# A change to a kernel

A Trainium2 kernel in Tile. Each change is traced through the code before it is run; then its result is given, and at the end why.

## The inputs

From the reference program:

~~~python
D_MODEL = 1024
BATCH = 1
SEQ = 512
DEPTH = 1
N_META = 16
ATTN_HEADS = 4
ATTN_DK = 64
ATTN_DV = 2 * ATTN_DK
ATTN_WIDTH = ATTN_HEADS * ATTN_DV
CONV_WIDTH = D_MODEL - ATTN_WIDTH
CONV_K = 3
MIX_WIDTH = ATTN_WIDTH + CONV_WIDTH
Q_COLS = ATTN_HEADS * 2 * ATTN_DK
K_COLS = Q_COLS
V_COLS = ATTN_WIDTH
IN_COLS = Q_COLS + K_COLS + V_COLS + 3 * CONV_WIDTH
Q_BLOCK = 128
REL_BUCKETS = 32
REL_MAX_DIST = 128
PEER_HEADS = 8
PEER_NKEYS = 128
PEER_N = PEER_NKEYS * PEER_NKEYS
PEER_DQ = 256
PEER_TOPK = 16
PEER_CHUNK = 256
DEEPNORM_ALPHA = (2 * DEPTH) ** 0.25
DEEPNORM_BETA = (8 * DEPTH) ** -0.25
LN_EPS = 1e-5
RMS_EPS = 1e-5
NEG_BIG = -1e30
kernel_name = "hymba_diffattn_shortconv_peer_deepnorm"
_first_inputs = setup_inputs
_narrow_inputs = setup_inputs
~~~

The reference program's inputs, by name, type and shape:

~~~text
x: float32 [1, 512, 1024]
meta_tokens: float32 [16, 1024]
ln_in_g: float32 [1024]
ln_in_b: float32 [1024]
rel_bias: float32 [32, 4]
w_in: float32 [1, 1024, 3072]
conv_w: float32 [1, 3, 512]
lambda_q1: float32 [1, 64]
lambda_k1: float32 [1, 64]
lambda_q2: float32 [1, 64]
lambda_k2: float32 [1, 64]
subln_g: float32 [1, 128]
w_out: float32 [1, 1024, 1024]
ln1_g: float32 [1, 1024]
ln1_b: float32 [1, 1024]
peer_w_q: float32 [1, 1024, 2048]
peer_sub_keys: float32 [1, 8, 2, 128, 128]
peer_u: float32 [1, 16384, 1024]
peer_v: float32 [1, 16384, 1024]
ln2_g: float32 [1, 1024]
ln2_b: float32 [1, 1024]
~~~

## The kernel

This version passes the check below. Parts that the changes do not touch are left out, as marked.

~~~python
import math
from contextlib import ExitStack
import numpy as np
import concourse.bass as bass
import concourse.tile as tile
from concourse import mybir
F32 = mybir.dt.float32
F16 = mybir.dt.float16
I32 = mybir.dt.int32
U32 = mybir.dt.uint32
AF = mybir.ActivationFunctionType
OP = mybir.AluOpType
AX = mybir.AxisListType
P = 128
D = 1024
KT = D // P
NM = 16
T = 512
NT = T // P
L = NM + T
H = 4
DK = 64
PH = 8
NK = 128
K = 16
ALPHA = 2.0 ** 0.25
EPS = 1e-5
NEG = -1e30
LAM0 = 0.8 - 0.6 * math.exp(0.0)
WS = 256.0
GS = 64.0
RW = 655
NB = 32
DT = 3
TD = DT * P
CT = 32
TB = 8
LAG = 3
LATE = 4
GG = 4
NSP = 36
NR = 20
SIDE = 3.1
def _bcast(ap, n):
    return bass.AP(tensor=ap.tensor, offset=ap.offset, ap=[[0, P], [1, n]])
def build(tc, A, out):
    nc = tc.nc
    V, S, G, PE, SY = nc.vector, nc.scalar, nc.gpsimd, nc.tensor, nc.sync
    PSUM, DRAM = bass.MemoryType.PSUM, bass.MemoryType.DRAM
    st = ExitStack()
    per = st.enter_context(tc.tile_pool(name="per", bufs=1))
    small = st.enter_context(tc.tile_pool(name="small", bufs=4))
    dram = st.enter_context(tc.tile_pool(name="dram", bufs=1, space=DRAM))
    psA = st.enter_context(tc.tile_pool(name="psA", bufs=2, space=PSUM))
    ps_ = st.enter_context(ExitStack())
    psB = ps_.enter_context(tc.tile_pool(name="psB", bufs=6, space=PSUM))
    def bank(dt=F32):
        return psB.tile([P, 512 if dt == F32 else 1024], dt, name="b" if dt == F32 else "bh", tag="b")
    def bankA():
        return psA.tile([P, 512], F32, name="pa")
    x1 = [per.tile([P, D], F32, name=f"x1_{i}") for i in range(NT)]
    tTh = per.tile([P, KT, L], F16, name="tTh")
    tTl = per.tile([P, KT, L], F16, name="tTl")
    ident = per.tile([P, P], F16, name="ident")
    mhalf = per.tile([P, 1], F32, name="mhalf")
    V.memset(mhalf, -0.5)
    def rstd(var, n, eps):
        ve = small.tile([P, 1], F32, name="ve")
        y = small.tile([P, 1], F32, name="ry")
        t = small.tile([P, 1], F32, name="rt")
        V.tensor_scalar(ve[:n], var, eps, None, op0=OP.add)
        G.tensor_tensor(y[:n], ve[:n], mhalf[:n], op=OP.pow)
        V.scalar_tensor_tensor(t[:n], y[:n], y[:n], ve[:n], op0=OP.mult, op1=OP.mult)
        V.tensor_scalar(t[:n], t[:n], -0.5, 1.5, op0=OP.mult, op1=OP.add)
        V.tensor_tensor(y[:n], y[:n], t[:n], op=OP.mult)
        return y
    def layer_norm(x, n, g, b, pool_add, act_norm=False, halves=None):
        stt = small.tile([P, 2, 6], F32, name="bst")
        mv = small.tile([P, 2], F32, name="bmv")
        for c in range(2):
            V.bn_stats(stt[:n, c, :], x[:n, c * 512:(c + 1) * 512])
        V.bn_aggr(mv[:n], stt[:n])
        r = rstd(mv[:n, 1:2], n, EPS)
        if halves:
            for c in range(2):
                cs = slice(c * 512, c * 512 + 512)
                y = x[:n, cs]
                V.tensor_scalar(y, y, mv[:n, 0:1], r[:n], op0=OP.subtract, op1=OP.mult)
                V.tensor_tensor(y, y, g[:n, cs], op=OP.mult)
                V.tensor_tensor(y, y, b[:n, cs], op=OP.add)
                halves(cs)
            return
        if act_norm:
            mr = small.tile([P, 1], F32, name="mr")
            V.scalar_tensor_tensor(mr[:n], mv[:n, 0:1], -1.0, r[:n], op0=OP.mult, op1=OP.mult)
            S.activation(x[:n], x[:n], AF.Identity, bias=mr[:n], scale=r[:n])
        else:
            V.tensor_scalar(x[:n], x[:n], mv[:n, 0:1], r[:n], op0=OP.subtract, op1=OP.mult)
        V.tensor_tensor(x[:n], x[:n], g[:n], op=OP.mult)
        (G if pool_add else V).tensor_tensor(x[:n], x[:n], b[:n], op=OP.add)
    def split(hi, lo, src, scale):
        S.activation(hi, src, AF.Copy, scale=scale)
        V.scalar_tensor_tensor(lo, src, scale, hi, op0=OP.mult, op1=OP.subtract)
    def split_pool(hi, lo, src, scale):
        S.activation(src, src, AF.Copy, scale=scale)
        S.activation(hi, src, AF.Copy)
        G.tensor_tensor(lo, src, hi, op=OP.subtract)
    rw = ExitStack()
    wst = rw.enter_context(tc.tile_pool(name="wst", bufs=3, side="right"))
    def split_rows(x, n, pool, lo_eng):
        xh = pool.tile([P, D], F16, name="xh")
        xl = pool.tile([P, D], F16, name="xl")
        S.activation(xh[:n], x[:n], AF.Copy)
        lo_eng.tensor_tensor(xl[:n], x[:n], xh[:n], op=OP.subtract)
        return xh, xl
    def rows_to_T(xs, n, c0, dve=False):
        for s, d in zip(xs, (tTh, tTl)):
            p = bank(F16).rearrange("p (k t) -> p k t", k=KT)
            for k in range(KT):
                PE.transpose(p[:, k, :n], s[:n, k * P:(k + 1) * P], ident[:n, :n])
            (S.copy if d is tTh and not dve else V.tensor_copy)(d[:, :, c0:c0 + n], p[:, :, :n])
    def load_w(src, nb, pool=False):
        wh = wst.tile([P, KT, 512], F16, name="wh")
        wl = wst.tile([P, KT, 512], F16, name="wl")
        for j in range(4):
            w = wst.tile([P, 2, 512], F32, name="w", bufs=4)
            s = slice(j * 2, j * 2 + 2)
            SY.dma_start(w, src[nb, :, s, :])
            (split_pool if pool else split)(wh[:, s, :], wl[:, s, :], w, WS)
        return wh, wl
    def mm3(o, lh, ll, rh, rl, nk, first=True, last=True):
        n = 0
        for k in range(nk):
            for a, b in ((lh, rh), (lh, rl), (ll, rh)):
                m = PE.matmul(o, a(k), b(k), start=first and n == 0, stop=last and n == 3 * nk - 1)
                n += 1
        return m
    def top16(o, oi, x, tmp):
        V.max(o[:, 0:8], x)
        V.max_index(oi[:, 0:8], o[:, 0:8], x)
        V.match_replace(out=tmp, in_to_replace=o[:, 0:8], in_values=x, imm_value=-3.0e38)
        V.max(o[:, 8:16], tmp)
        V.max_index(oi[:, 8:16], o[:, 8:16], tmp)
    with ExitStack() as s1:
        q = s1.enter_context(tc.tile_pool(name="q", bufs=1))
        lnv = [q.tile([P, D], F32, name=f"lnv{j}") for j in range(2)]
        xm = q.tile([NM, D], F32, name="xm", tag="gc")
        SY.dma_start(x1[0], A["x"][0:P, :])
        SY.dma_start(lnv[0], _bcast(A["ln_in_g"], D))
        SY.dma_start(lnv[1], _bcast(A["ln_in_b"], D))
        SY.dma_start(ident, A["ident"])
        SY.dma_start(x1[1], A["x"][P:2 * P, :])
        bias = [q.tile([P, L], F32, name=f"bias{h}") for h in range(H)]
        lam = q.tile([P, 1], F32, name="lam")
        ld = q.tile([P, 2], F32, name="ld")
        sg = q.tile([P, P], F32, name="sg")
        cw = q.tile([P, 4, 3], F32, name="cw")
        wk = s1.enter_context(tc.tile_pool(name="wk", bufs=2))
        lv = wk.tile([P, 4, DK], F32, name="lv", tag="y", bufs=1)
        qh = q.tile([P, H, T], F16, name="qh")
        ql = q.tile([P, H, T], F16, name="ql")
        kh = q.tile([P, H, L], F16, name="kh")
        kl = q.tile([P, H, L], F16, name="kl")
        vh = q.tile([P, NT, T], F16, name="vh")
        vl = q.tile([P, NT, T], F16, name="vl")
        vmh = q.tile([NM, T], F16, name="vmh")
        vml = q.tile([NM, T], F16, name="vml")
        mixh = q.tile([P, KT, T], F16, name="mixh")
        mixl = q.tile([P, KT, T], F16, name="mixl")
        gc = q.tile([P, 4, 2 + T], F32, name="gc", tag="gc")
        def projT(w, c, r0, r1):
            p = bank()
            cs = slice(c * P, (c + 1) * P)
            mm3(p[:, :r1 - r0], lambda k: w[0][:, k, cs], lambda k: w[1][:, k, cs],
                lambda k: tTh[:, k, r0:r1], lambda k: tTl[:, k, r0:r1], KT)
            return p[:, :r1 - r0]
        W = {}
        def tile_v(i):
            n = NM if i < 0 else P
            r0 = 0 if i < 0 else NM + i * P
            x = xm if i < 0 else x1[i]
            if i == 0:
                xh = wk.tile([P, D], F16, name="xh")
                xl = wk.tile([P, D], F16, name="xl")
                def half(cs):
                    S.activation(xh[:, cs], x[:, cs], AF.Copy)
                    V.tensor_tensor(xl[:, cs], x[:, cs], xh[:, cs], op=OP.subtract)
                layer_norm(x, n, *lnv, pool_add=False, halves=half)
                rows_to_T((xh, xl), n, r0)
            else:
                layer_norm(x, n, *lnv, pool_add=i > 1, act_norm=i > 0)
                rows_to_T(split_rows(x, n, wk, G if i > 1 else V), n, r0)
            if "v" not in W:
                W["v"] = load_w(A["w_in"], 2)
                SY.dma_start(xm, A["meta_tokens"])
                for k in range(2, NT):
                    SY.dma_start(x1[k], A["x"][k * P:(k + 1) * P, :])
            wv = W["v"]
            p = bank()
            mm3(p[:n], lambda k: tTh[:, k, r0:r0 + n], lambda k: tTl[:, k, r0:r0 + n],
                lambda k: wv[0][:, k, :], lambda k: wv[1][:, k, :], KT)
            if i < 0:
                split(vmh, vml, p[:n], 1.0 / WS)
            else:
                split(vh[:, i, :], vl[:, i, :], p[:n], 1.0 / WS)
        for i in (0, 1, 2, 3, -1):
            tile_v(i)
        wkk = load_w(A["w_in"], 1)
        oh = wk.tile([NB + 1, RW], F32, name="bkt", tag="lg")
        SY.dma_start(oh, A["bucket"])
        rb = wk.tile([NB + 1, H], F32, name="rb", bufs=1)
        V.memset(rb[NB:NB + 1, :], NEG)
        SY.dma_start(rb[:NB, :], A["rel_bias"])
        row = wk.tile([H, RW], F32, name="row", tag="lg")
        for c0, c1 in ((0, 512), (512, RW)):
            p = bank()
            PE.matmul(p[:H, :c1 - c0], rb, oh[:, c0:c1], start=True, stop=True)
            S.copy(row[:, c0:c1], p[:H, :c1 - c0])
        drow = dram.tile([H, RW], F32, name="drow")
        scr = dram.tile([H, P, RW], F32, name="scr")
        S.dma_start(drow, row)
        dr, sk = drow[:, :], scr[:, :, :]
        G.dma_start(scr, bass.AP(tensor=dr.tensor, offset=dr.offset, ap=[[RW, H], [0, P], [1, RW]]))
        for h in range(H):
            G.dma_start(bias[h], bass.AP(tensor=sk.tensor, offset=sk.offset + h * P * RW + 127,
                                         ap=[[RW - 1, P], [1, L]]))
        for j, n in enumerate(("lambda_q1", "lambda_k1", "lambda_q2", "lambda_k2")):
            SY.dma_start(lv[:, j, :], _bcast(A[n], DK))
        SY.dma_start(sg, _bcast(A["subln_g"], P))
        SY.dma_start(cw, A["conv_w"])
        wq_ = load_w(A["w_in"], 0)
        for h in range(H):
            split(kh[:, h, :NM], kl[:, h, :NM], projT(wkk, h, 0, NM), 1.0 / WS)
            split(kh[:, h, NM:], kl[:, h, NM:], projT(wkk, h, NM, L), 1.0 / WS)
        SY.dma_start(lnv[0], _bcast(A["ln1_g"], D))
        SY.dma_start(lnv[1], _bcast(A["ln1_b"], D))
        for i in range(NT):
            S.activation(x1[i], x1[i], AF.Copy, scale=ALPHA)
        for j in range(2):
            V.scalar_tensor_tensor(lv[:, 2 * j, :], lv[:, 2 * j, :], 1.0, lv[:, 2 * j + 1, :],
                                   op0=OP.mult, op1=OP.mult, accum_out=ld[:, j:j + 1])
        S.activation(ld, ld, AF.Exp)
        V.tensor_tensor(lam, ld[:, 0:1], ld[:, 1:2], op=OP.subtract)
        V.tensor_scalar(lam, lam, LAM0, None, op0=OP.add)
        V.tensor_scalar(sg, sg, 1.0 - LAM0, None, op0=OP.mult)
        for h in range(H):
            split(qh[:, h, :], ql[:, h, :], projT(wq_, h, NM, L), 1.0 / WS)
        def conv_gc(c):
            if c == 0:
                W["gc"] = load_w(A["w_in"], 4, pool=True)
            S.activation(gc[:, c, :2], projT(W["gc"], c, NM - 2, NM), AF.Copy, scale=1.0 / WS)
            S.activation(gc[:, c, 2:], projT(W["gc"], c, NM, L), AF.Copy, scale=1.0 / WS)
        def conv_z(c):
            if c == 0:
                W["z"] = load_w(A["w_in"], 5, pool=True)
            for s, r0, r1 in ((slice(0, 2), NM - 2, NM), (slice(2, 2 + T), NM, L)):
                V.scalar_tensor_tensor(gc[:, c, s], projT(W["z"], c, r0, r1), 1.0 / WS, gc[:, c, s],
                                       op0=OP.mult, op1=OP.mult)
        def conv_gb(c):
            if c == 0:
                W["gb"] = load_w(A["w_in"], 3, pool=True)
            y = wk.tile([P, T], F32, name="y", bufs=1)
            V.tensor_scalar(y, gc[:, c, 2:], cw[:, c, 2:3], None, op0=OP.mult)
            V.scalar_tensor_tensor(y, gc[:, c, 1:1 + T], cw[:, c, 1:2], y, op0=OP.mult, op1=OP.add)
            V.scalar_tensor_tensor(y, gc[:, c, :T], cw[:, c, 0:1], y, op0=OP.mult, op1=OP.add)
            V.scalar_tensor_tensor(y, projT(W["gb"], c, NM, L), 1.0 / WS, y, op0=OP.mult, op1=OP.mult)
            S.activation(mixh[:, 4 + c, :], y, AF.Copy)
            V.tensor_tensor(mixl[:, 4 + c, :], y, mixh[:, 4 + c, :], op=OP.subtract)
        def out_proj(i, nb):
            for b in range(2):
                if ("wo", b) not in W:
                    W["wo", b] = load_w(A["w_out"], b, pool=True)
            p = bank()
            w = W["wo", nb]
            ts = slice(i * P, (i + 1) * P)
            mm3(p, lambda k: mixh[:, k, ts], lambda k: mixl[:, k, ts],
                lambda k: w[0][:, k, :], lambda k: w[1][:, k, :], KT)
            c = slice(nb * 512, nb * 512 + 512)
            V.scalar_tensor_tensor(x1[i][:, c], p, 1.0 / WS, x1[i][:, c], op0=OP.mult, op1=OP.add)
            if nb == 1:
                last = i >= 2
                layer_norm(x1[i], P, *lnv, pool_add=not last, act_norm=not last)
                W["x", i] = split_rows(x1[i], P, wk, V if last else G)
        def out_T(i):
            rows_to_T(W["x", i], P, NM + i * P, dve=i == NT - 1)
            if i:
                S.activation(x1[i], x1[i], AF.Copy, scale=ALPHA)
        pp_, pt_, o_ = {}, {}, {}
        def att_a(i, h):
            c0 = 384 - P * i
            w = NM + P * (i + 1)
            lg = wk.tile([P, 2, L], F32, name="lg")
            qs = slice(i * P, (i + 1) * P)
            for m in range(2):
                r = slice(m * DK, (m + 1) * DK)
                for f0 in range(0, w, 512):
                    f1 = min(w, f0 + 512)
                    p = bankA()
                    mm3(p[:, :f1 - f0], lambda k: qh[r, h, qs], lambda k: ql[r, h, qs],
                        lambda k: kh[r, h, f0:f1], lambda k: kl[r, h, f0:f1], 1)
                    V.scalar_tensor_tensor(lg[:, m, f0:f1], p[:, :f1 - f0], DK ** -0.5,
                                           bias[h][:, c0 + f0:c0 + f1], op0=OP.mult, op1=OP.add)
            nm = small.tile([P, 2], F32, name="nm")
            z = small.tile([P, 2], F32, name="z")
            V.tensor_reduce(nm, lg[:, :, :w], axis=AX.X, op=OP.max, negate=True)
            for m in range(2):
                S.activation(lg[:, m, :w], lg[:, m, :w], AF.Exp, bias=nm[:, m:m + 1],
                             accum_out=z[:, m:m + 1])
            ph = wk.tile([P, 2, L], F16, name="ph", bufs=3)
            pl = wk.tile([P, 2, L], F16, name="pl")
            S.activation(ph[:, :, :w], lg[:, :, :w], AF.Copy)
            G.tensor_tensor(pl[:, :, :w], lg[:, :, :w], ph[:, :, :w], op=OP.subtract)
            pp_[i, h] = ph, pl, z
        def att_t(i, h):
            nb = i + 1
            ph, pl, z = pp_.pop((i, h))
            pT = wk.tile([P, 2, 2, NT, P], F16, name="pT")
            pTm = wk.tile([NM, 2, 2, P], F16, name="pTm")
            tm = bank(F16).rearrange("p (a m t) -> p a m t", a=4, m=2)
            for a, s in enumerate((ph, pl)):
                t = bank(F16).rearrange("p (m b t) -> p m b t", m=2, b=4)
                for m in range(2):
                    PE.transpose(tm[:NM, a, m, :], s[:, m, :NM], ident)
                    for b in range(nb):
                        PE.transpose(t[:, m, b, :], s[:, m, NM + b * P:NM + (b + 1) * P], ident)
                (S.copy if a == 0 else V.tensor_copy)(pT[:, a, :, :nb, :], t[:, :, :nb, :])
            S.copy(pTm, tm[:NM, :2])
            pt_[i, h] = pT, pTm, z
        def att_b(i, h):
            nb = i + 1
            pT, pTm, z = pt_.pop((i, h))
            po = bank()
            hs = slice(h * P, (h + 1) * P)
            for m in range(2):
                o = po[:, m * P:(m + 1) * P]
                mm3(o, lambda k: pTm[:, 0, m, :], lambda k: pTm[:, 1, m, :],
                    lambda k: vmh[:, hs], lambda k: vml[:, hs], 1, last=False)
                mm3(o, lambda k: pT[:, 0, m, k, :], lambda k: pT[:, 1, m, k, :],
                    lambda k: vh[:, k, hs], lambda k: vl[:, k, hs], nb, first=False)
            rz = small.tile([P, 2], F32, name="rz")
            V.reciprocal(rz, z)
            V.tensor_tensor(rz[:, 1:2], rz[:, 1:2], lam, op=OP.mult)
            o0 = wk.tile([P, P], F32, name="o0")
            o1 = wk.tile([P, P], F32, name="o1")
            V.tensor_scalar(o1, po[:, P:2 * P], rz[:, 1:2], None, op0=OP.mult)
            V.scalar_tensor_tensor(o0, po[:, :P], rz[:, 0:1], o1, op0=OP.mult, op1=OP.subtract)
            ss = small.tile([P, 1], F32, name="ss")
            V.scalar_tensor_tensor(o1, o0, 1.0 / P, o0, op0=OP.mult, op1=OP.mult, accum_out=ss)
            r = rstd(ss, P, EPS)
            V.scalar_tensor_tensor(o0, o0, r, sg, op0=OP.mult, op1=OP.mult)
            oh_ = wk.tile([P, 2, P], F16, name="ohl")
            S.activation(oh_[:, 0, :], o0, AF.Copy)
            V.tensor_tensor(oh_[:, 1, :], o0, oh_[:, 0, :], op=OP.subtract)
            o_[i, h] = oh_
        def att_c(i, h):
            oh_ = o_.pop((i, h))
            t = bank(F16)
            for a in range(2):
                PE.transpose(t[:, a * P:(a + 1) * P], oh_[:, a, :], ident)
            S.copy(mixh[:, h, i * P:(i + 1) * P], t[:, :P])
            V.tensor_copy(mixl[:, h, i * P:(i + 1) * P], t[:, P:2 * P])
        units = [(i, h) for i in range(NT) for h in range(H)]
        fill = [(f, (c,)) for f in (conv_gc, conv_z, conv_gb) for c in range(4)]
        fill += [(out_proj, (0, 0)), (out_proj, (0, 1)),
                 (out_proj, (1, 0)), (lambda: (out_proj(1, 1), out_T(0)), ())]
        att_a(*units[0])
        att_a(*units[1])
        for n, u in enumerate(units):
            if n + 2 < len(units):
                att_a(*units[n + 2])
            att_t(*u)
            if fill:
                f, args = fill.pop(0)
                f(*args)
            att_b(*u)
            if n:
                att_c(*units[n - 1])
        for i in range(2, NT):
            for nb in range(2):
                if (i, nb) == (NT - 1, 0):
                    att_c(*units[-1])
                out_proj(i, nb)
            out_T(i - 1)
        wqs = {0: load_w(A["w_q"], 0)}
        pq0 = [bank() for _ in range(4)]
        def pq_mm(w, pq, r0, r1):
            for c in range(4):
                cs = slice(c * P, (c + 1) * P)
                mm3(pq[c][:, r0:r1], lambda k: w[0][:, k, cs], lambda k: w[1][:, k, cs],
                    lambda k: tTh[:, k, NM + r0:NM + r1], lambda k: tTl[:, k, NM + r0:NM + r1], KT)
        pq_mm(wqs[0], pq0, 0, 384)
        out_T(NT - 1)
        pq_mm(wqs[0], pq0, 384, 512)
    per2 = st.enter_context(tc.tile_pool(name="per2", bufs=1))
    iot = per2.tile([P, NK], F16, name="iot", tag="g0")
    SY.dma_start(iot, A["iota"])
    svt = per2.tile([P, NT, PH, 2, K], F32, name="svt", tag="g1")
    sv = [svt[:, i] for i in range(NT)]
    iv = [per2.tile([P, PH, 2, K], U32, name=f"iv{i}") for i in range(NT)]
    gscr = dram.tile([P, NK // GG, DT * (P // CT), GG * CT], F32, name="gscr")
    ascr = dram.tile([NK, P, TD], F32, name="ascr")
    i16 = per2.tile([P, K, K], F16, name="i16")
    SY.dma_start(i16, A["iota16"])
    idx = per2.tile([P, P], I32, name="idx")
    gat = per2.tile([P, P], F32, name="gat")
    gact = per2.tile([P, P], F32, name="gact")
    acc = per2.tile([P, D], F32, name="acc")
    up = st.enter_context(tc.tile_pool(name="up", bufs=2))
    actp = st.enter_context(tc.tile_pool(name="actp", bufs=NR))
    lastu = [None]
    apair = [None]
    UHL = {}
    def u_load(n1):
        uf = up.tile([P, KT, NK], F32, name="uf", bufs=5)
        SY.dma_start(uf, A["uT"][n1])
        uh = up.tile([P, KT, NK], F16, name="uh", bufs=3)
        ul = up.tile([P, KT, NK], F16, name="ul", bufs=3)
        split(uh, ul, uf, WS)
        UHL[n1] = uh, ul
    def u_prod(n1):
        if n1 not in UHL:
            u_load(n1)
        uh, ul = UHL.pop(n1)
        p = bankA()
        lastu[0] = mm3(p[:, :TD], lambda k: uh[:, k, :], lambda k: ul[:, k, :],
                       lambda k: tTh[:, k, NM + P:], lambda k: tTl[:, k, NM + P:], KT)
        if n1 % 2 == 0:
            apair[0] = actp.tile([P, 2, TD], F32, name="act", bufs=NR // 2)
        a = apair[0][:, n1 % 2, :]
        S.activation(a, p[:, :TD], AF.Gelu, scale=1.0 / WS)
        return a
    ACT = {}
    def u_first(n1):
        if n1 not in UHL:
            u_load(n1)
        if n1 + 1 < NSP + NR:
            u_load(n1 + 1)
        ACT[n1] = u_prod(n1)
        if n1 < NSP:
            del ACT[n1]
            if n1 % 2:
                G.dma_start(ascr[n1 - 1:n1 + 1].rearrange("n p t -> p n t"), apair[0])
    with ExitStack() as s5:
        kp = s5.enter_context(tc.tile_pool(name="kp", bufs=1, side="right"))
        keyh = kp.tile([P, PH, 2, NK], F16, name="keyh")
        keyl = kp.tile([P, PH, 2, NK], F16, name="keyl")
        for hf in range(4):
            kf = kp.tile([P, 2, 2, NK], F32, name="kf")
            SY.dma_start(kf, A["keysT"][:, 2 * hf:2 * hf + 2])
            split(keyh[:, 2 * hf:2 * hf + 2], keyl[:, 2 * hf:2 * hf + 2], kf, WS)
        for nb in range(4):
            if nb < 3:
                wqs[nb + 1] = load_w(A["w_q"], nb + 1, pool=True)
            w = wqs.pop(nb)
            if nb == 0:
                pq = pq0
            else:
                pq = [bank() for _ in range(4)]
                pq_mm(w, pq, 0, 512)
            todo = []
            for hh in range(2):
                h = nb * 2 + hh
                pqh = kp.tile([P, 2, T], F16, name="pqh", bufs=2)
                pql = kp.tile([P, 2, T], F16, name="pql", bufs=2)
                for j in range(2):
                    split(pqh[:, j, :], pql[:, j, :], pq[2 * hh + j], 1.0 / WS)
                for i in range(NT):
                    ts = slice(i * P, (i + 1) * P)
                    p = bankA()
                    for j in range(2):
                        mm3(p[:, j * NK:(j + 1) * NK], lambda k: pqh[:, j, ts], lambda k: pql[:, j, ts],
                            lambda k: keyh[:, h, j, :], lambda k: keyl[:, h, j, :], 1)
                    sc = kp.tile([P, 2, NK], F32, name="sc", bufs=8)
                    S.activation(sc, p[:, :2 * NK].rearrange("p (j n) -> p j n", j=2), AF.Copy,
                                 scale=1.0 / WS)
                    todo.append((h, i, sc))
            for n, (h, i, sc) in enumerate(todo):
                if nb == 3 and n % 3 == 0:
                    u_first(n // 3)
                s2 = kp.tile([P, 2, NK], F32, name="s2", bufs=2)
# ... lines 481 to 483 left out
    gw = st.enter_context(tc.tile_pool(name="gw", bufs=LAG))
    tk = ExitStack()
    tkp = tk.enter_context(tc.tile_pool(name="tkp", bufs=1, side="right"))
    NC_ = 80
    def finish_topk(i):
        cand = tkp.tile([P, PH, NC_], F32, name="cand")
        c2 = tkp.tile([P, PH, NC_], F32, name="c2", tag="soh")
# ... lines 491 to 496 left out
        sc = tkp.tile([P, PH, K], F32, name="tsc")
        ci = tkp.tile([P, PH, K], U32, name="tci")
# ... lines 499 to 502 left out
        t = [tkp.tile([P, PH, K], U32, name=f"ti{j}") for j in range(2)]
        fs = tkp.tile([P, 4, PH, K], F32, name="tf", tag="cand")
        f = [fs[:, j] for j in range(4)]
        V.tensor_scalar(t[0], ci, 3, None, op0=OP.logical_shift_right)
        V.tensor_scalar(t[1], ci, 7, None, op0=OP.bitwise_and)
        V.tensor_copy(f[0], t[0])
        V.tensor_copy(f[1], t[1])
        V.scalar_tensor_tensor(f[2], f[0], 9.0, f[1], op0=OP.is_equal, op1=OP.mult)
        V.tensor_tensor(f[1], f[1], f[2], op=OP.subtract)
        V.tensor_scalar(f[3], f[0], 1.0, 8.0, op0=OP.is_equal, op1=OP.mult)
        ab = tkp.tile([P, 2, PH, K], F16, name="ab")
# ... lines 514 to 516 left out
        ivh = tkp.tile([P, PH, 2, K], F16, name="ivh")
        V.tensor_copy(ivh, iv[i])
        yield 2.0
        sel = [tkp.tile([P, PH, K], F16, name=f"sel{j}") for j in range(2)]
        for j in range(2):
            o = tkp.tile([P, PH, K, K], F16, name="soh", tag="soh")
# ... lines 523 to 530 left out
        d = tkp.tile([P, PH, K], F32, name="td")
        V.tensor_tensor(d, sc, sc[:, :, 0:1].to_broadcast([P, PH, K]), op=OP.subtract)
        S.activation(d, d, AF.Exp)
        z = tkp.tile([P, PH], F32, name="tz")
        V.tensor_reduce(z, d, axis=AX.X, op=OP.add)
        V.reciprocal(z, z)
        V.tensor_tensor(d, d, z.unsqueeze(2).to_broadcast([P, PH, K]), op=OP.mult)
# ... lines 538 to 544 left out
        gh = tkp.tile([P, 2, P], F16, name="gh")
# ... lines 546 to 552 left out
        gT = tkp.tile([P, 4, P, 2], F16, name="gT", bufs=2)
# ... lines 554 to 557 left out
        row = iot.unsqueeze(1).to_broadcast([P, TB, NK]).rearrange("p t (m e) -> p t m e", e=2)
        stg = None
        prev = []
        def expand(o1, rh, rl, stg, b0):
            for t0 in range(0, TB, 4):
                pg = bank()
                for tt in range(4):
                    for r, fl_ in ((rh, True), (rl, False)):
                        PE.matmul(pg[:, tt * NK:(tt + 1) * NK], r[:, t0 + tt, :], o1[:, t0 + tt, :],
                                  start=fl_, stop=not fl_)
                S.copy(stg[:, :, b0 + t0:b0 + t0 + 4].rearrange("p n t -> p t n"),
                       pg.rearrange("p (t n) -> p t n", t=4))
        def flush():
            c, b0, o1, rh, rl, stg = prev.pop(0)
            with tc.issue_after(lastu[0].ins):
                expand(o1, rh, rl, stg, b0)
            if b0 + TB == CT:
                G.dma_start(gscr[:, :, (i - 1) * (P // CT) + c, :], stg.rearrange("p (g j) t -> p g (j t)", j=GG))
        for c in range(P // CT):
            for b0 in range(0, CT, TB):
                if b0 == 0:
                    stg = tkp.tile([P, NK, CT], F32, name="stg", bufs=2)
                ts = slice(c * CT + b0, c * CT + b0 + TB)
                o1 = tkp.tile([P, TB, NK], F16, name="oh1", bufs=3)
                o2 = tkp.tile([P, TB, NK], F16, name="oh2", bufs=2)
                rh = tkp.tile([P, TB, NK], F16, name="rh", bufs=3)
                rl = tkp.tile([P, TB, NK], F16, name="rl", bufs=3)
# ... lines 585 to 597 left out
    def g_issue():
        j = issued[0]
        if j == P:
            return
        issued[0] += 1
        uv = gw.tile([P, 2 * D], F32, name="grow")
        G.indirect_dma_start(out=uv, out_offset=None, in_=A["peer_uv"],
                             in_offset=bass.IndirectOffsetOnAxis(ap=idx[:, j:j + 1], axis=0))
        pend.append((j, uv))
    def g_dot():
        j, uv = pend[0]
        c = gact[:, j:j + 1]
        V.scalar_tensor_tensor(uv[:, :D], uv[:, :D], 1.0, x1[0], op0=OP.mult, op1=OP.mult, accum_out=c)
        S.activation(c, c, AF.Gelu)
        S.activation(c, c, AF.Copy, scale=gat[:, j:j + 1])
    def g_acc():
        j, uv = pend.pop(0)
        c = gact[:, j:j + 1]
        if j == 0:
            V.tensor_scalar(acc, uv[:, D:], c, None, op0=OP.mult)
        else:
            V.scalar_tensor_tensor(acc, uv[:, D:], c, acc, op0=OP.mult, op1=OP.add)
        return j == P - 1
    turn = [0]
    def g_step(mv):
        last = False
        with tc.issue_after(mv.ins):
            if turn[0] % 2 == 0:
                g_dot()
            else:
                last = g_acc()
                g_issue()
        turn[0] += 1
        return last
    def side_work():
        for i in (1, 2, 3, 0):
            yield from finish_topk(i)
# ... lines 635 to 644 left out
    for _ in side:
        pass
    for _ in range(LAG):
# ... lines 648 to 650 left out
    psO = st.enter_context(tc.tile_pool(name="psO", bufs=1, space=PSUM))
    vp = st.enter_context(tc.tile_pool(name="vp", bufs=2, side="right"))
    po = [[psO.tile([P, 512], F32, name=f"po{i}{c}") for c in range(2)] for i in range(DT)]
    gb2 = [per2.tile([P, D], F32, name=f"ln2{j}", tag=f"g{j}") for j in range(2)]
# ... lines 655 to 669 left out
    def finish(i):
        x = x1[i]
        bs = small.tile([P, 2, 6], F32, name="bst")
        mv = small.tile([P, 2], F32, name="bmv")
# ... lines 674 to 680 left out
        mr = small.tile([P, 1], F32, name="mr")
# ... lines 682 to 695 left out
    GR, AL = {}, {}
    def load_g(gi):
        g = order[gi]
        GR[g] = vp.tile([P, DT * (P // CT), GG, CT], F32, name="gr")
        SY.dma_start(GR[g].rearrange("p c n t -> p (c n t)"), gscr[:, g].rearrange("p c m -> p (c m)"))
    def prep(k):
        n1 = seq[k]
        g, j = divmod(n1, GG)
        if n1 < NSP:
            if j % 2 == 0:
                AL[n1] = vp.tile([P, 2, TD], F32, name="aload")
                SY.dma_start(AL[n1], ascr[n1:n1 + 2].rearrange("n p t -> p n t"))
            ACT[n1] = AL[n1 - j % 2][:, j % 2, :]
        elif n1 >= NSP + NR:
            ACT[n1] = u_prod(n1)
    load_g(0)
    prep(0)
    for k, n1 in enumerate(seq):
# ... lines 714 to 719 left out
        vf = vp.tile([P, D], F32, name="vf", bufs=5)
        SY.dma_start(vf, A["vL"][n1])
        vh = vp.tile([P, D], F16, name="pvh", bufs=LATE)
        vl = vp.tile([P, D], F16, name="pvl", bufs=LATE)
        w = vp.tile([P, TD], F32, name="w")
        wh = vp.tile([P, TD], F16, name="wwh", bufs=LATE)
        wl = vp.tile([P, TD], F16, name="wwl", bufs=LATE)
        mv = V.tensor_tensor(w.rearrange("p (c t) -> p c t", t=CT), a.rearrange("p (c t) -> p c t", t=CT),
                             GR[g][:, :, j, :], op=OP.mult)
        S.activation(wh, w, AF.Copy)
        split(vh, vl, vf, WS)
        V.tensor_tensor(wl, w, wh, op=OP.subtract)
        if k < NK - LATE:
            for x, y, f in ((wh, vh, True), (wh, vl, False), (wl, vh, False)):
                for i in range(DT):
                    ts = slice(i * P, (i + 1) * P)
                    for c in range(2):
                        PE.matmul(po[i][c], x[:, ts], y[:, c * 512:(c + 1) * 512],
                                  start=f and k == 0, stop=False)
        else:
            late.append((wh, wl, vh, vl))
        gbud += (2 * P + 2) / (tot * GG * 0.975) * wgt(g)
        while gbud >= 1:
            gbud -= 1
            if g_step(mv):
                gbud = -1e9
                V.scalar_tensor_tensor(x1[0], x1[0], ALPHA, acc, op0=OP.mult, op1=OP.add)
                layer_norm(x1[0], P, *gb2, pool_add=True)
                SY.dma_start(out[0:P, :], x1[0])
    for i in range(DT):
        ts = slice(i * P, (i + 1) * P)
        for c in range(2):
            for k, (wh, wl, vh, vl) in enumerate(late):
                for x, y, l in ((wh, vh, False), (wh, vl, False), (wl, vh, True)):
                    PE.matmul(po[i][c], x[:, ts], y[:, c * 512:(c + 1) * 512],
                              start=False, stop=l and k == len(late) - 1)
        finish(i + 1)
    assert gbud < -1e6
    st.close()
def layout(inp):
    f = lambda n: np.asarray(inp[n])
    a = {}
    a["x"] = f("x")[0]
# ... lines 763 to 783 left out
    lg = 16 + (np.log(np.maximum(n, 1).astype(np.float32) / np.float32(16))
               / np.float32(math.log(8)) * np.float32(16)).astype(np.int32)
# ... lines 786 to 791 left out
def kernel(**inputs):
    import concourse.bacc as _bacc
    from concourse.bass_utils import run_bass_kernel_spmd as _run
    nc = _bacc.Bacc("TRN2", target_bir_lowering=False, num_devices=1)
    arrays = layout(inputs)
    aps = {k: nc.dram_tensor(k, a.shape, mybir.dt.from_np(a.dtype), kind="ExternalInput").ap()
           for k, a in arrays.items()}
    out = nc.dram_tensor("out_0_dram", (T, D), F32, kind="ExternalOutput").ap()
    with tile.TileContext(nc) as tc:
        build(tc, aps, out)
    r = _run(nc, [arrays], core_ids=[0])
    return r.results[0]["out_0_dram"].reshape(1, T, D)
~~~

## The check

Each version is built for the chip and then run in the instruction-level simulator with its race detector on. The run must end, and the outputs must be finite and agree with the reference within bounds. A version can fail by a data race, a semaphore race, a deadlock, NaN or inf, wrong values, a read of memory that it has not written, or a refusal by the build. The simulator fills memory that was never written with NaN and refuses most reads of bytes that still belong to an earlier tile. Tile gives a tile its slot at its first write; tiles of one tag take their slots in the order in which the code first writes them, while other ready work may be reordered; a deadlock over slots is found when the kernel is built.

## Change 1, to the kernel above

~~~diff
--- before.py
+++ after.py
@@ -74,44 +74,30 @@
         V.tensor_scalar(t[:n], t[:n], -0.5, 1.5, op0=OP.mult, op1=OP.add)
         V.tensor_tensor(y[:n], y[:n], t[:n], op=OP.mult)
         return y
-    def layer_norm(x, n, g, b, pool_add, act_norm=False, halves=None):
+    def layer_norm(x, n, g, b, halves=None):
         stt = small.tile([P, 2, 6], F32, name="bst")
         mv = small.tile([P, 2], F32, name="bmv")
         for c in range(2):
             V.bn_stats(stt[:n, c, :], x[:n, c * 512:(c + 1) * 512])
         V.bn_aggr(mv[:n], stt[:n])
         r = rstd(mv[:n, 1:2], n, EPS)
-        if halves:
-            for c in range(2):
-                cs = slice(c * 512, c * 512 + 512)
-                y = x[:n, cs]
-                V.tensor_scalar(y, y, mv[:n, 0:1], r[:n], op0=OP.subtract, op1=OP.mult)
-                V.tensor_tensor(y, y, g[:n, cs], op=OP.mult)
-                V.tensor_tensor(y, y, b[:n, cs], op=OP.add)
+        for c in range(2) if halves else (None,):
+            cs = slice(0, D) if c is None else slice(c * 512, c * 512 + 512)
+            y = x[:n, cs]
+            V.scalar_tensor_tensor(y, y, mv[:n, 0:1], g[:n, cs], op0=OP.subtract, op1=OP.mult)
+            V.scalar_tensor_tensor(y, y, r[:n], b[:n, cs], op0=OP.mult, op1=OP.add)
+            if halves:
                 halves(cs)
-            return
-        if act_norm:
-            mr = small.tile([P, 1], F32, name="mr")
-            V.scalar_tensor_tensor(mr[:n], mv[:n, 0:1], -1.0, r[:n], op0=OP.mult, op1=OP.mult)
-            S.activation(x[:n], x[:n], AF.Identity, bias=mr[:n], scale=r[:n])
-        else:
-            V.tensor_scalar(x[:n], x[:n], mv[:n, 0:1], r[:n], op0=OP.subtract, op1=OP.mult)
-        V.tensor_tensor(x[:n], x[:n], g[:n], op=OP.mult)
-        (G if pool_add else V).tensor_tensor(x[:n], x[:n], b[:n], op=OP.add)
     def split(hi, lo, src, scale):
         S.activation(hi, src, AF.Copy, scale=scale)
         V.scalar_tensor_tensor(lo, src, scale, hi, op0=OP.mult, op1=OP.subtract)
-    def split_pool(hi, lo, src, scale):
-        S.activation(src, src, AF.Copy, scale=scale)
-        S.activation(hi, src, AF.Copy)
-        G.tensor_tensor(lo, src, hi, op=OP.subtract)
     rw = ExitStack()
     wst = rw.enter_context(tc.tile_pool(name="wst", bufs=3, side="right"))
-    def split_rows(x, n, pool, lo_eng):
+    def split_rows(x, n, pool):
         xh = pool.tile([P, D], F16, name="xh")
         xl = pool.tile([P, D], F16, name="xl")
         S.activation(xh[:n], x[:n], AF.Copy)
-        lo_eng.tensor_tensor(xl[:n], x[:n], xh[:n], op=OP.subtract)
+        V.tensor_tensor(xl[:n], x[:n], xh[:n], op=OP.subtract)
         return xh, xl
     def rows_to_T(xs, n, c0, dve=False):
         for s, d in zip(xs, (tTh, tTl)):
@@ -119,14 +105,14 @@
             for k in range(KT):
                 PE.transpose(p[:, k, :n], s[:n, k * P:(k + 1) * P], ident[:n, :n])
             (S.copy if d is tTh and not dve else V.tensor_copy)(d[:, :, c0:c0 + n], p[:, :, :n])
-    def load_w(src, nb, pool=False):
+    def load_w(src, nb):
         wh = wst.tile([P, KT, 512], F16, name="wh")
         wl = wst.tile([P, KT, 512], F16, name="wl")
         for j in range(4):
             w = wst.tile([P, 2, 512], F32, name="w", bufs=4)
             s = slice(j * 2, j * 2 + 2)
             SY.dma_start(w, src[nb, :, s, :])
-            (split_pool if pool else split)(wh[:, s, :], wl[:, s, :], w, WS)
+            split(wh[:, s, :], wl[:, s, :], w, WS)
         return wh, wl
     def mm3(o, lh, ll, rh, rl, nk, first=True, last=True):
         n = 0
@@ -163,8 +149,7 @@
         kl = q.tile([P, H, L], F16, name="kl")
         vh = q.tile([P, NT, T], F16, name="vh")
         vl = q.tile([P, NT, T], F16, name="vl")
-        vmh = q.tile([NM, T], F16, name="vmh")
-        vml = q.tile([NM, T], F16, name="vml")
+        vm = q.tile([P, T], F16, name="vm")
         mixh = q.tile([P, KT, T], F16, name="mixh")
         mixl = q.tile([P, KT, T], F16, name="mixl")
         gc = q.tile([P, 4, 2 + T], F32, name="gc", tag="gc")
@@ -185,24 +170,33 @@
                 def half(cs):
                     S.activation(xh[:, cs], x[:, cs], AF.Copy)
                     V.tensor_tensor(xl[:, cs], x[:, cs], xh[:, cs], op=OP.subtract)
-                layer_norm(x, n, *lnv, pool_add=False, halves=half)
+                layer_norm(x, n, *lnv, halves=half)
                 rows_to_T((xh, xl), n, r0)
             else:
-                layer_norm(x, n, *lnv, pool_add=i > 1, act_norm=i > 0)
-                rows_to_T(split_rows(x, n, wk, G if i > 1 else V), n, r0)
+                layer_norm(x, n, *lnv)
+                rows_to_T(split_rows(x, n, wk), n, r0)
             if "v" not in W:
                 W["v"] = load_w(A["w_in"], 2)
                 SY.dma_start(xm, A["meta_tokens"])
                 for k in range(2, NT):
                     SY.dma_start(x1[k], A["x"][k * P:(k + 1) * P, :])
             wv = W["v"]
+            a, b = tTh[:, :, r0:r0 + n], tTl[:, :, r0:r0 + n]
+            if i < 0:
+                a, b = (wk.tile([P, KT, P], F16, name=f"xrep{e}", tag=t) for e, t in enumerate(("xh", "xl")))
+                for d, s in ((a, tTh), (b, tTl)):
+                    S.copy(d.rearrange("p k (r t) -> p k r t", t=NM),
+                           s[:, :, :NM].unsqueeze(2).to_broadcast([P, KT, P // NM, NM]))
             p = bank()
-            mm3(p[:n], lambda k: tTh[:, k, r0:r0 + n], lambda k: tTl[:, k, r0:r0 + n],
+            mm3(p, lambda k: a[:, k, :], lambda k: b[:, k, :],
                 lambda k: wv[0][:, k, :], lambda k: wv[1][:, k, :], KT)
             if i < 0:
-                split(vmh, vml, p[:n], 1.0 / WS)
+                S.activation(vm, p, AF.Copy, scale=1.0 / WS)
+                for r in (32, 96):
+                    r = slice(r, r + 32)
+                    V.scalar_tensor_tensor(vm[r], p[r], 1.0 / WS, vm[r], op0=OP.mult, op1=OP.subtract)
             else:
-                split(vh[:, i, :], vl[:, i, :], p[:n], 1.0 / WS)
+                split(vh[:, i, :], vl[:, i, :], p, 1.0 / WS)
         for i in (0, 1, 2, 3, -1):
             tile_v(i)
         wkk = load_w(A["w_in"], 1)
@@ -247,18 +241,18 @@
             split(qh[:, h, :], ql[:, h, :], projT(wq_, h, NM, L), 1.0 / WS)
         def conv_gc(c):
             if c == 0:
-                W["gc"] = load_w(A["w_in"], 4, pool=True)
+                W["gc"] = load_w(A["w_in"], 4)
             S.activation(gc[:, c, :2], projT(W["gc"], c, NM - 2, NM), AF.Copy, scale=1.0 / WS)
             S.activation(gc[:, c, 2:], projT(W["gc"], c, NM, L), AF.Copy, scale=1.0 / WS)
         def conv_z(c):
             if c == 0:
-                W["z"] = load_w(A["w_in"], 5, pool=True)
+                W["z"] = load_w(A["w_in"], 5)
             for s, r0, r1 in ((slice(0, 2), NM - 2, NM), (slice(2, 2 + T), NM, L)):
                 V.scalar_tensor_tensor(gc[:, c, s], projT(W["z"], c, r0, r1), 1.0 / WS, gc[:, c, s],
                                        op0=OP.mult, op1=OP.mult)
         def conv_gb(c):
             if c == 0:
-                W["gb"] = load_w(A["w_in"], 3, pool=True)
+                W["gb"] = load_w(A["w_in"], 3)
             y = wk.tile([P, T], F32, name="y", bufs=1)
             V.tensor_scalar(y, gc[:, c, 2:], cw[:, c, 2:3], None, op0=OP.mult)
             V.scalar_tensor_tensor(y, gc[:, c, 1:1 + T], cw[:, c, 1:2], y, op0=OP.mult, op1=OP.add)
@@ -269,7 +263,7 @@
         def out_proj(i, nb):
             for b in range(2):
                 if ("wo", b) not in W:
-                    W["wo", b] = load_w(A["w_out"], b, pool=True)
+                    W["wo", b] = load_w(A["w_out"], b)
             p = bank()
             w = W["wo", nb]
             ts = slice(i * P, (i + 1) * P)
@@ -278,9 +272,8 @@
             c = slice(nb * 512, nb * 512 + 512)
             V.scalar_tensor_tensor(x1[i][:, c], p, 1.0 / WS, x1[i][:, c], op0=OP.mult, op1=OP.add)
             if nb == 1:
-                last = i >= 2
-                layer_norm(x1[i], P, *lnv, pool_add=not last, act_norm=not last)
-                W["x", i] = split_rows(x1[i], P, wk, V if last else G)
+                layer_norm(x1[i], P, *lnv)
+                W["x", i] = split_rows(x1[i], P, wk)
         def out_T(i):
             rows_to_T(W["x", i], P, NM + i * P, dve=i == NT - 1)
             if i:
@@ -291,13 +284,14 @@
             w = NM + P * (i + 1)
             lg = wk.tile([P, 2, L], F32, name="lg")
             qs = slice(i * P, (i + 1) * P)
-            for m in range(2):
-                r = slice(m * DK, (m + 1) * DK)
-                for f0 in range(0, w, 512):
-                    f1 = min(w, f0 + 512)
-                    p = bankA()
-                    mm3(p[:, :f1 - f0], lambda k: qh[r, h, qs], lambda k: ql[r, h, qs],
-                        lambda k: kh[r, h, f0:f1], lambda k: kl[r, h, f0:f1], 1)
+            rs_ = [slice(m * DK, (m + 1) * DK) for m in range(2)]
+            for f0 in range(0, w, 512):
+                f1 = min(w, f0 + 512)
+                ps = [bankA() if f0 == 0 else bank() for _ in range(2)]
+                for e, (a, b) in enumerate(((qh, kh), (qh, kl), (ql, kh))):
+                    for r, p in zip(rs_, ps):
+                        PE.matmul(p[:, :f1 - f0], a[r, h, qs], b[r, h, f0:f1], start=e == 0, stop=e == 2)
+                for m, p in enumerate(ps):
                     V.scalar_tensor_tensor(lg[:, m, f0:f1], p[:, :f1 - f0], DK ** -0.5,
                                            bias[h][:, c0 + f0:c0 + f1], op0=OP.mult, op1=OP.add)
             nm = small.tile([P, 2], F32, name="nm")
@@ -306,25 +300,29 @@
             for m in range(2):
                 S.activation(lg[:, m, :w], lg[:, m, :w], AF.Exp, bias=nm[:, m:m + 1],
                              accum_out=z[:, m:m + 1])
-            ph = wk.tile([P, 2, L], F16, name="ph", bufs=3)
-            pl = wk.tile([P, 2, L], F16, name="pl")
-            S.activation(ph[:, :, :w], lg[:, :, :w], AF.Copy)
-            G.tensor_tensor(pl[:, :, :w], lg[:, :, :w], ph[:, :, :w], op=OP.subtract)
-            pp_[i, h] = ph, pl, z
+            ph = wk.tile([P, 2, T], F16, name="ph", bufs=3)
+            pl = wk.tile([P, 2, T], F16, name="pl")
+            pm = wk.tile([P, 2, 2, 2, NM], F16, name="pm", bufs=3)
+            lm = lg[:, :, :NM].unsqueeze(2).to_broadcast([P, 2, 2, NM])
+            S.activation(pm[:, :, :, 0, :], lm, AF.Copy)
+            V.tensor_tensor(pm[:, :, :, 1, :], lm, pm[:, :, :, 0, :], op=OP.subtract)
+            S.activation(ph[:, :, :w - NM], lg[:, :, NM:w], AF.Copy)
+            V.tensor_tensor(pl[:, :, :w - NM], lg[:, :, NM:w], ph[:, :, :w - NM], op=OP.subtract)
+            pp_[i, h] = ph, pl, pm, z
         def att_t(i, h):
             nb = i + 1
-            ph, pl, z = pp_.pop((i, h))
+            ph, pl, pm, z = pp_.pop((i, h))
             pT = wk.tile([P, 2, 2, NT, P], F16, name="pT")
-            pTm = wk.tile([NM, 2, 2, P], F16, name="pTm")
-            tm = bank(F16).rearrange("p (a m t) -> p a m t", a=4, m=2)
+            pTm = wk.tile([P, P], F16, name="pTm")
             for a, s in enumerate((ph, pl)):
                 t = bank(F16).rearrange("p (m b t) -> p m b t", m=2, b=4)
                 for m in range(2):
-                    PE.transpose(tm[:NM, a, m, :], s[:, m, :NM], ident)
                     for b in range(nb):
-                        PE.transpose(t[:, m, b, :], s[:, m, NM + b * P:NM + (b + 1) * P], ident)
+                        PE.transpose(t[:, m, b, :], s[:, m, b * P:(b + 1) * P], ident)
                 (S.copy if a == 0 else V.tensor_copy)(pT[:, a, :, :nb, :], t[:, :, :nb, :])
-            S.copy(pTm, tm[:NM, :2])
+            tm = bank(F16)
+            PE.transpose(tm[:, :P], pm.rearrange("p m r a t -> p (m r a t)"), ident)
+            S.copy(pTm, tm[:, :P])
             pt_[i, h] = pT, pTm, z
         def att_b(i, h):
             nb = i + 1
@@ -333,8 +331,8 @@
             hs = slice(h * P, (h + 1) * P)
             for m in range(2):
                 o = po[:, m * P:(m + 1) * P]
-                mm3(o, lambda k: pTm[:, 0, m, :], lambda k: pTm[:, 1, m, :],
-                    lambda k: vmh[:, hs], lambda k: vml[:, hs], 1, last=False)
+                r = slice(m * 64, m * 64 + 64)
+                PE.matmul(o, pTm[r, :], vm[r, hs], start=True, stop=False)
                 mm3(o, lambda k: pT[:, 0, m, k, :], lambda k: pT[:, 1, m, k, :],
                     lambda k: vh[:, k, hs], lambda k: vl[:, k, hs], nb, first=False)
             rz = small.tile([P, 2], F32, name="rz")
@@ -360,35 +358,38 @@
             S.copy(mixh[:, h, i * P:(i + 1) * P], t[:, :P])
             V.tensor_copy(mixl[:, h, i * P:(i + 1) * P], t[:, P:2 * P])
         units = [(i, h) for i in range(NT) for h in range(H)]
-        fill = [(f, (c,)) for f in (conv_gc, conv_z, conv_gb) for c in range(4)]
-        fill += [(out_proj, (0, 0)), (out_proj, (0, 1)),
-                 (out_proj, (1, 0)), (lambda: (out_proj(1, 1), out_T(0)), ())]
+        conv = [(f, c) for f in (conv_gc, conv_z, conv_gb) for c in range(4)]
+        fill = [conv[2 * n:2 * n + 2] for n in range(4)] + [[c] for c in conv[8:]]
+        fill += [[(out_proj, 0, 0)], [(out_proj, 0, 1)], [(out_proj, 1, 0)],
+                 [(out_proj, 1, 1), (out_T, 0)], [(out_T, 1)], [(out_proj, 2, 0)], [(out_proj, 2, 1)], []]
+        wqs = {}
         att_a(*units[0])
         att_a(*units[1])
         for n, u in enumerate(units):
             if n + 2 < len(units):
                 att_a(*units[n + 2])
             att_t(*u)
-            if fill:
-                f, args = fill.pop(0)
+            for f, *args in fill[n]:
                 f(*args)
+            if n == 10:
+                wqs[0] = load_w(A["w_q"], 0)
             att_b(*u)
             if n:
                 att_c(*units[n - 1])
-        for i in range(2, NT):
-            for nb in range(2):
-                if (i, nb) == (NT - 1, 0):
-                    att_c(*units[-1])
-                out_proj(i, nb)
-            out_T(i - 1)
-        wqs = {0: load_w(A["w_q"], 0)}
-        pq0 = [bank() for _ in range(4)]
-        def pq_mm(w, pq, r0, r1):
-            for c in range(4):
+        pq0 = [None] * 4
+        def pq_mm(w, pq, r0, r1, cc=range(4)):
+            for c in cc:
+                if pq[c] is None:
+                    pq[c] = bank()
                 cs = slice(c * P, (c + 1) * P)
                 mm3(pq[c][:, r0:r1], lambda k: w[0][:, k, cs], lambda k: w[1][:, k, cs],
                     lambda k: tTh[:, k, NM + r0:NM + r1], lambda k: tTl[:, k, NM + r0:NM + r1], KT)
-        pq_mm(wqs[0], pq0, 0, 384)
+        out_T(2)
+        pq_mm(wqs[0], pq0, 0, 384, (0, 1))
+        att_c(*units[-1])
+        out_proj(3, 0)
+        out_proj(3, 1)
+        pq_mm(wqs[0], pq0, 0, 384, (2, 3))
         out_T(NT - 1)
         pq_mm(wqs[0], pq0, 384, 512)
     per2 = st.enter_context(tc.tile_pool(name="per2", bufs=1))
@@ -450,12 +451,12 @@
             split(keyh[:, 2 * hf:2 * hf + 2], keyl[:, 2 * hf:2 * hf + 2], kf, WS)
         for nb in range(4):
             if nb < 3:
-                wqs[nb + 1] = load_w(A["w_q"], nb + 1, pool=True)
+                wqs[nb + 1] = load_w(A["w_q"], nb + 1)
             w = wqs.pop(nb)
             if nb == 0:
                 pq = pq0
             else:
-                pq = [bank() for _ in range(4)]
+                pq = [None] * 4
                 pq_mm(w, pq, 0, 512)
             todo = []
             for hh in range(2):
@@ -744,7 +745,7 @@
             if g_step(mv):
                 gbud = -1e9
                 V.scalar_tensor_tensor(x1[0], x1[0], ALPHA, acc, op0=OP.mult, op1=OP.add)
-                layer_norm(x1[0], P, *gb2, pool_add=True)
+                layer_norm(x1[0], P, *gb2)
                 SY.dma_start(out[0:P, :], x1[0])
     for i in range(DT):
         ts = slice(i * P, (i + 1) * P)
~~~

### Trace

1. Hunks in order.
- `layer_norm`: two `scalar_tensor_tensor` per slice; `pool_add`, `act_norm`, `split_pool` removed.
- `split_rows`, `load_w`: low halves now on VectorE.
- `vm` [128,512] F16 replaces `vmh`/`vml`.
- `tile_v`: `xrep0/1` on tags `xh`/`xl`; full-height matmul; in-place low half in `vm`.
- conv and `out_proj`: call signatures only.
- `att_a`: two PSUM tiles per chunk, interleaved matmuls; `ph`/`pl` [P,2,T]; new `pm`.
- `att_t`: one transpose of `pm` into `tm`; `pTm` [P,P].
- `att_b`: one K=64 matmul on partitions m*64 into `po`.
- `fill` reordered; `w_q` block 0 loaded at n=10; tail reordered; `pq` allocated lazily.
- Later hunks: signatures, `pq = [None] * 4`.

2. Is the norm unchanged? (x−mean)·g, then ·r + b, equals the old formula up to rounding. `y`, `g`, `b` and the scalars all start at partition 0. `split` forms `src*256 - hi`, as `split_pool` did.

3. Is `xrep` filled before use? `rows_to_T(..., n=16, c0=0)` writes `tTh[:, :, :16]` first. The copy writes [128,8,8,16], so column j holds meta token j%16. The size is 2048 B, equal to `xh`. The tag has two slots; the meta `xh` and `xrep0` coexist, and tile 3's `xh` is released after its transposes. No cycle forms.

4. Does the meta product add up? `p` row j is v of token j%16. `vm` holds hi everywhere, then rows 32–63 and 96–127 become `p/WS - vm`, the low part. Both operands start at 32 or 96, 32 partitions each, one in PSUM. `pm` flattens to m*64 + r*32 + a*16 + t. For m=0: rows 0–15 ph·vh, 16–31 pl·vh, 32–47 ph·vl, 48–63 pl·vl. The sum is (ph+pl)(vh+vl). For m=1 rows 64–127 repeat this. The arithmetic is right, and all 128 columns of `pm` are written.

5. Do the score matmuls share a bank across row tiles? m=0 uses partitions 0–63, m=1 uses 64–127, each with its own tile from `ps`. Both `psA` slots are taken and each is released by its VectorE read. For i=3, w=528, chunk 512–528 uses two `psB` tiles. Each group starts at e=0 in its own bank. Separate live tiles mean separate banks.

6. Are the `ph` offsets right? i=0: w=144, `ph[:, :, :128]` gets `lg[16:144]`, transposed at b=0. i=3: 512 columns, b=0..3. The `pl` tag has two slots: `att_a(n+2)` writes `pl` after `att_t(n)` frees one. `pl` is now written on VectorE, and `att_a(n+2)` stands ahead of `att_t(n)` in the code. Is that a cycle? `att_t(n)` reads `pl(n)` only by PE transposes, into a `psB` bank, needing nothing from `pl(n+2)`. Tile may reorder ready work of other tags, so the release is reachable.

7. Do different row tiles write one bank in `att_b`? `po` is one bank. The TensorE sequence is:
- A: `PE.matmul(o, pTm[0:64], vm[0:64, hs], start=True)`, columns 0–127, rows 0–63 of the array.
- `mm3`, K=128, 3·nb matmuls into columns 0–127.
- B: `pTm[64:128]`, `vm[64:128]`, columns 128–255, rows 64–127.
- `mm3`, K=128, columns 128–255.

A and B are different row tiles of the 64-row mode, both writing all four quadrants of the same bank. The Trainium skill, "PSUM — Partial Sum Buffer", states that different row tiles may not access one bank at the same time, that software must synchronise them, and that two such writes raise the collision error or give wrong sums. Tile gives two TensorE instructions queue order only. No wait lies between A and B: no other engine reads `po` until `V.tensor_scalar(o1, po[:, P:2 * P], ...)`.

8. Do the K=128 matmuls in between close it? The Trainium skill, "TensorE: Matmul & The Clock Gate", states that matmuls start and end in program order, and that they run concurrently when in distinct row groups. At least three full-height matmuls lie between A and B, and these use rows that both need, which suggests A has streamed before B starts. That is an inference; no semaphore states it. The order of B against the m=0 `mm3` is also not held by a wait. Tile's bank tracking leaves TensorE pairs in queue order, so the order is kept, but without a wait. The old meta matmuls used partitions 0–15 for both m, so every write began at row 0. B is the first matmul starting at row 64 into a shared bank. The suspicion stays open.

9. Written-bits: B's `start=True` clears the bank after m=0's group has finished in program order; data stays. This pattern is the same two-group sequence as before and is sound if order holds.

10. Do `wst` slots (three each for `wh` and `wl`) cycle? First writes: gc n=0, z n=2, gb n=4, wo0 and wo1 n=8, `w_q`0 n=10. `conv_gb(3)` runs at n=7, so gb is released. gc and z are done by n=3. From n=10, wo0, wo1 and `w_q`0 fill three slots. `w_q`1 waits for `out_proj(3, 0)`, which does not depend on it. No cycle.

11. Is `mix` ready? `att_c(units[3])` runs at n=4, before `out_proj(0, 0)` at n=8. Tile 1 finishes at n=8, read at n=10. Tile 2 finishes at n=12, read at n=13. Tile 3 finishes at `att_c(*units[-1])`, ahead of `out_proj(3, 0)`. `tTh` is overwritten first at n=11, after the last conv projection at n=7.

12. `xh` slots: x0 written n=9, x1 n=11, `out_T(0)` n=11, `out_T(1)` n=12, x2 n=14, `out_T(2)` before x3. Never more than two live.

13. Tail banks: `pq0` holds two, then four of six; `out_T(3)` takes two. `pq_mm(..., 0, 384)` reads tiles 0–2, all transposed. The second range starts a new group in columns 384–511 after the first has ended, leaving its data.

14. Space: `vm` saves 1024 B; `ph`/`pl` shrink 64 B × 5; `pTm` shrinks 768 B × 2; `pm` adds 768 B. The total falls. `finish`, `finish_topk` and `layout` are partly left out and untouched.

15. Weighing: arithmetic, initialisation, slots and space close. The open item is `att_b`, where row tiles at partitions 0 and 64 write one PSUM bank with queue order only, first met at unit (0,0). The full-height matmuls between them may satisfy the check, so a pass remains plausible, but no wait closes it. The forecast is a PSUM bank conflict.

Verdict before the run: it fails with a data race (chance of passing: 40 in 100).

### Result

The version failed with a data race.

~~~text
PsumBankConflict: PSUM bank conflict (core 0): PE WRITE(b_1076) and the earlier PE WRITE(b_1076) both use PSUM bank 7, partitions 0-31, and nothing orders them: the earlier instruction is PE instruction #1218 and engine PE is only synchronized with PE instructions through #1024. PSUM collision: two Tensor Engine matmuls from different row tiles (stationary operands at SBUF partitions 0 and 64, tiling mode 64x128) write the same PSUM bank quadrant (partitions 0-127 and 0-127) without ordering. The PE array runs different row tiles of one tiling mode concurrently; on trn2 this is NRT error 1004 (PSUM_COLLISION) at 4 or more fp32 columns per matmul and silently wrong sums at 1-2 columns.
Prior Instruction I-1077 :  PE Matmult out=[dt.float32@b_1076_set:[[512, 128], [1, 128]]] in=[dt.float16@vm_110_set:[[512, 64], [1, 128]], dt.float16@pTm_942_set:[[128, 64], [1, 128]]] start_tensor_calc=True stop_tensor_calc=False tile_size=(64, 128) tile_position=(0, 0) ldweights=False 
Current Instruction I-1081 :  PE Matmult out=[dt.float32@b_1076_set+128:[[512, 128], [1, 128]]] in=[dt.float16@vm_110_set+32768:[[512, 64], [1, 128]], dt.float16@pTm_942_set+8192:[[128, 64], [1, 128]]] start_tensor_calc=True stop_tensor_calc=False tile_size=(64, 128) tile_position=(64, 0) ldweights=False 
~~~

## Trying a fix

Step 7 found it: I-1077 (`pTm_942`, row tile 0) and I-1081 (row tile 64) are its A and B, both writing `b_1076`; the latter starts at column 128. The repair tried gives each `m` its own bank, keeping the K=64 matmuls on both halves of `pTm` and `vm`.

~~~diff
--- before.py
+++ after.py
@@ -328,8 +328,8 @@
             nb = i + 1
             pT, pTm, z = pt_.pop((i, h))
-            po = bank()
+            po = [bank() for _ in range(2)]
             hs = slice(h * P, (h + 1) * P)
             for m in range(2):
-                o = po[:, m * P:(m + 1) * P]
+                o = po[m][:, :P]
                 r = slice(m * 64, m * 64 + 64)
                 PE.matmul(o, pTm[r, :], vm[r, hs], start=True, stop=False)
@@ -341,6 +341,6 @@
             o0 = wk.tile([P, P], F32, name="o0")
             o1 = wk.tile([P, P], F32, name="o1")
-            V.tensor_scalar(o1, po[:, P:2 * P], rz[:, 1:2], None, op0=OP.mult)
-            V.scalar_tensor_tensor(o0, po[:, :P], rz[:, 0:1], o1, op0=OP.mult, op1=OP.subtract)
+            V.tensor_scalar(o1, po[1][:, :P], rz[:, 1:2], None, op0=OP.mult)
+            V.scalar_tensor_tensor(o0, po[0][:, :P], rz[:, 0:1], o1, op0=OP.mult, op1=OP.subtract)
             ss = small.tile([P, 1], F32, name="ss")
             V.scalar_tensor_tensor(o1, o0, 1.0 / P, o0, op0=OP.mult, op1=OP.mult, accum_out=ss)
~~~

Two live tiles hold separate banks, so the row tiles at 0 and 64 no longer meet; reuse of either bank waits for its VectorE read. `att_b` now takes two of six `psB` slots. `att_t` takes three and `att_a` two for i=3, but each is released by its own copy or read, so no cycle over slots is seen. The score matmuls already use separate tiles. A second, hidden fault is the remaining risk. Chance of passing: 88 in 100.

The patched version passed the check.

The run confirms that separate banks remove the reported conflict and that the extra `psB` slot causes no deadlock; the patched version was not run on a chip. It cures the fault: both K=64 matmuls stay, and no bank receives K=64 writes from row tiles 0 and 64 without a wait between them. It gives up one more of the six `psB` slots per `att_b` call. The printed code shows no other place to mend: `att_a` already uses a tile per row tile.

## Why change 1 failed

The rule comes from the Trainium skill, "PSUM — Partial Sum Buffer": matmuls of different row tiles may not write one bank at the same time, and software must order them. Disjoint columns of that bank give no such order. Before the change all meta matmuls of `att_b` started at partition 0, so they shared a row tile and queue order was enough. Harm on a chip is unsettled (not run), because full-height matmuls stand between the two writes.

The trace in hindsight. Step 7 decided it, and it holds. The result settles step 8's doubt for the checker only: full-height matmuls between the pair are not accepted as ordering. The inference that A "has streamed before B starts" stays untested on a chip, and the messages do not show how close to A Tile scheduled B. Step 6 rested on Tile reordering ready work. Both versions were built without a slot deadlock, which settles the slot questions of steps 3, 6, 10, 12 and 13. The pass bears out the arithmetic of step 4, which the first run did not reach as a verdict.

To carry over. When a change makes matmuls take operands from different start partitions (here 0 and 64), list the PSUM tile each one writes. For different row tiles of one tiling mode that write the same PSUM bank quadrant, disjoint columns, with only other matmuls between the writes, are not accepted as ordering; separate banks, or a wait or an explicit drain between the writes, cure it.
